# A change to a kernel

A Trainium2 kernel in Tile for eight cores. Each change is traced through the code before it is run; then its result is given, and at the end why.

## The inputs

From the reference program:

~~~python
D_MODEL = 1024
BATCH = 1
SEQ = 1024
DEPTH = 1
CHUNK = 64
Q_BLOCK = 128
N_HEADS_ATTN = 8
HEAD_DIM = 64
V_HEAD_DIM = 2 * HEAD_DIM
QK_WIDTH = N_HEADS_ATTN * 2 * HEAD_DIM
ATTN_WIDTH = N_HEADS_ATTN * V_HEAD_DIM
POOL_WINDOWS = (2, 4, 8, 16)
N_POOL_GROUPS = len(POOL_WINDOWS)
POOL_WIDTH = D_MODEL
POOL_GROUP_WIDTH = POOL_WIDTH // N_POOL_GROUPS
N_BRANCHES = 2
IN_WIDTH = 2 * QK_WIDTH + ATTN_WIDTH + POOL_WIDTH + N_BRANCHES * D_MODEL
D_FF = 4 * D_MODEL
NUM_BUCKETS = 32
MAX_DISTANCE = 128
NORM_EPS = 1e-6
SUBLN_EPS = 1e-5
NEG_INF = -1e30
kernel_name = "chunk_causal_diffattn_pool_gated_hybrid"
_drawn_inputs = setup_float32
def setup_float32(seed: int = 0) -> dict:
    key = jax.random.key(0)
    ks = jax.random.split(key, 20)
    f32 = jnp.float32
    nrm = lambda k, shape, s: jax.random.normal(k, shape, f32) * s
    return {
        "x": nrm(ks[0], (BATCH, SEQ, D_MODEL), 1.0),
        "ln_mix_g": 1.0 + nrm(ks[1], (DEPTH, D_MODEL), 0.02),
        "w_in": nrm(ks[2], (DEPTH, D_MODEL, IN_WIDTH), D_MODEL ** -0.5),
        "rel_bias_table": nrm(ks[3], (NUM_BUCKETS, N_HEADS_ATTN), 0.5),
        "lambda_q1": nrm(ks[4], (DEPTH, HEAD_DIM), 0.1),
        "lambda_k1": nrm(ks[5], (DEPTH, HEAD_DIM), 0.1),
        "lambda_q2": nrm(ks[6], (DEPTH, HEAD_DIM), 0.1),
        "lambda_k2": nrm(ks[7], (DEPTH, HEAD_DIM), 0.1),
        "subln_g": 1.0 + nrm(ks[8], (DEPTH, V_HEAD_DIM), 0.02),
        "w_proj_attn": nrm(ks[9], (DEPTH, ATTN_WIDTH, D_MODEL), ATTN_WIDTH ** -0.5),
        "w_pool_grp": nrm(ks[10], (DEPTH, N_POOL_GROUPS, POOL_GROUP_WIDTH, POOL_GROUP_WIDTH), POOL_GROUP_WIDTH ** -0.5),
        "pool_scale": 1.0 + nrm(ks[11], (DEPTH, POOL_WIDTH), 0.02),
        "w_proj_pool": nrm(ks[12], (DEPTH, POOL_WIDTH, D_MODEL), POOL_WIDTH ** -0.5),
        "w_out": nrm(ks[13], (DEPTH, D_MODEL, D_MODEL), D_MODEL ** -0.5),
        "ln_mlp_g": 1.0 + nrm(ks[14], (DEPTH, D_MODEL), 0.02),
        "w_mlp_up": nrm(ks[15], (DEPTH, D_MODEL, D_FF), D_MODEL ** -0.5),
        "w_mlp_down": nrm(ks[16], (DEPTH, D_FF, D_MODEL), D_FF ** -0.5),
        "ln_final_g": 1.0 + nrm(ks[17], (D_MODEL,), 0.02),
    }
def setup_float32(seed=0):
    import zlib
    import numpy as np
    out = dict(_drawn_inputs(seed))
    spreads = {}
    factors = {'ln_mix_g': 2.938,
     'lambda_k1': 4.504,
     'lambda_q2': 4.8,
     'subln_g': 53.491,
     'pool_scale': 17.472,
     'ln_mlp_g': 10.74,
     'ln_final_g': 8.198}
    for name, (base, spread) in spreads.items():
        noise = np.random.default_rng([zlib.crc32(name.encode()), seed]).standard_normal(out[name].shape)
        drawn = base * np.exp(spread * noise) if base else spread * noise
        out[name] = __import__('jax').numpy.asarray(drawn.astype(out[name].dtype))
    for name, factor in factors.items():
        out[name] = (out[name] * factor).astype(out[name].dtype)
    return out
def setup_inputs():
    return {k: jnp.asarray(v).astype(jnp.bfloat16) for k, v in setup_float32(0).items()}
~~~

## The kernel

This version passes the check below.

~~~python
import math
import numpy as np
import ml_dtypes
from concourse import mybir, bass
from concourse.libnrt import PhysicalAddress, get_dma_mask_from_physical, logical_to_physical_core_id
from concourse.kernels.custom_comms.operand import DstId, remote_transfer
BF = mybir.dt.bfloat16
F32 = mybir.dt.float32
ALU = mybir.AluOpType
ACTF = mybir.ActivationFunctionType
AX = mybir.AxisListType
GR = [list(range(8))]
P = 128
EPS = 1e-6
SUB_EPS = 1e-5
LAM_INIT = 0.8 - 0.6 * math.exp(-0.3 * 0)
def input_shard_spec():
    c = ("core_a", "core_b", "hbm")
    return {"rel_bias_table": (None, c)}
def _bucket(rel):
    nb, max_exact = 16, 8
    out = []
    for r in rel:
        n = abs(int(r))
        b = nb if r > 0 else 0
        if n < max_exact:
            out.append(b + n)
        else:
            v = np.log(np.float32(n) / np.float32(max_exact)) / np.float32(math.log(128 / max_exact)) * np.float32(nb - max_exact)
            out.append(b + min(max_exact + int(np.float32(v)), nb - 1))
    return out
def _onehot():
    rel = [n - 255 for n in range(384)]
    m = np.zeros((32, 384), np.float32)
    for n, b in enumerate(_bucket(rel)):
        m[b, n] += 1.0
        m[15, n] -= 1.0
    return m
def _band():
    t = np.zeros((8, 128, 4, 128), np.float32)
    tp, tt = np.meshgrid(np.arange(128), np.arange(128), indexing="ij")
    eye = np.eye(128, dtype=np.float32)
    for c in range(8):
        w = (2, 4, 8, 16)[c // 2]
        inside = (tt - tp >= 0) & (tt - tp < w)
        t[c, :, 0] = inside / w - eye
        t[c, :, 1] = (tt + 128 - tp < w) / w
        first = inside / np.minimum(tt + 1, w) - eye
        hi = first.astype(ml_dtypes.bfloat16).astype(np.float32)
        t[c, :, 2] = hi
        t[c, :, 3] = first - hi
    return t.reshape(8 * 128, 512).astype(ml_dtypes.bfloat16)
def _cores(arm):
    lg = arm.logical
    me = lg % 8
    node4 = arm.node_id_4 & 1
    phys = [logical_to_physical_core_id(lg - me + r, node4, trn_type="TRN2") for r in range(8)]
    return me, phys
def _a2a(tc, cc, sem, src, dst):
    for arm in tc.SwitchCoreId([mybir.EngineType.Pool], n=256):
        me, phys = _cores(arm)
        masks = [get_dma_mask_from_physical(phys[me], phys[r]) for r in range(8)]
        taken, tr = 0, []
        for r in sorted(range(8), key=lambda r: bin(masks[r]).count("1")):
            free = masks[r] & ~taken
            eng = [e for e in range(16) if free >> e & 1][:2]
            m = sum(1 << e for e in eng)
            taken |= m
            pa = PhysicalAddress.from_phys(phys[r])
            tr.append(remote_transfer(dst_ids=[DstId(rid=pa.rid, pnc=pa.pnc)], dma_engine_mask=m,
                                      remote_sem=cc.sems[sem].sem, src=src[:, r, :], dst=dst[:, me, :]))
        cc.remote_dma_fused(tr)
    cc.wait_inc(cc.sems[sem], 16, acquire=[dst[:]])
def _send0(tc, cc, sem, src, dst, waits=(), done=()):
    for arm in tc.SwitchCoreId([mybir.EngineType.Pool], n=256):
        me, phys = _cores(arm)
        m = get_dma_mask_from_physical(phys[me], phys[0])
        eng = [e for e in range(16) if m >> e & 1][:8]
        pa = PhysicalAddress.from_phys(phys[0])
        cc.remote_dma_fused([remote_transfer(dst_ids=[DstId(rid=pa.rid, pnc=pa.pnc)],
                                             dma_engine_mask=sum(1 << e for e in eng),
                                             remote_sem=cc.sems[sem].sem, src=src, dst=dst(me))],
                            local_sem=cc.sems[-1])
        if me == 0:
            for k, t in waits:
                cc.wait_inc(cc.sems[k], 64, acquire=[t[:]])
        if done:
            cc.wait_inc(cc.sems[-1], 8 * len(done), acquire_for_writing=list(done), block_collective=True)
def kernel(tc, ins, outs):
    nc = tc.nc
    out = outs[0]
    V, S, G, T, SP = nc.vector, nc.scalar, nc.gpsimd, nc.tensor, nc.sync
    ident_d = nc.inline_tensor(np.eye(128).astype(ml_dtypes.bfloat16), name="c_ident")
    flip_d = nc.inline_tensor(np.ascontiguousarray(np.eye(128)[::-1]).astype(ml_dtypes.bfloat16), name="c_flip")
    oh_d = nc.inline_tensor(_onehot().astype(ml_dtypes.bfloat16), name="c_onehot")
    band_d = nc.inline_tensor(_band(), name="c_band")
    x_d = ins["x"][0]
    win_d = ins["w_in"][0].rearrange("(k p) (s c) -> p k s c", p=P, s=6)
    with tc.sbuf_pool(name="keep", bufs=1) as kp, \
         tc.sbuf_pool(name="wts", bufs=13) as wp, \
         tc.sbuf_pool(name="work", bufs=2) as wk, \
         tc.sbuf_pool(name="small", bufs=4) as sp4, \
         tc.psum_pool(name="ps", bufs=2) as pp, \
         nc.allow_non_contiguous_dma(reason="small strided loads"), \
         nc.allow_low_precision(reason="bf16 operands"), \
         tc.manual_schedule():
        early = tc.sbuf_pool(name="early", bufs=1, side="right")
        ep = early.__enter__()
        xt = [ep.tile([P, 1024], BF, name=f"x{i}") for i in range(8)]
        win = [ep.tile([P, 8, P], BF, name=f"win{s}") for s in range(4)]
        wg = ep.tile([P, 8, 256], BF, name="wg")
        ident = kp.tile([P, P], BF, name="ident")
        flip = kp.tile([P, P], BF, name="flip")
        g1 = kp.tile([P, 8], BF, name="g1")
        tab = kp.tile([32, 1], BF, name="tab")
        oh = ep.tile([32, 384], BF, name="oh")
        for i in range(4):
            SP.dma_start(out=xt[i][:], in_=x_d[i * P:(i + 1) * P, :])
        G.dma_start(out=ident[:], in_=ident_d[:, :])
        G.dma_start(out=tab[:], in_=ins["rel_bias_table"][:, :])
        G.dma_start(out=oh[:], in_=oh_d[:, :])
        G.dma_start(out=g1[:], in_=ins["ln_mix_g"][0].rearrange("(k p) -> p k", p=P))
        G.dma_start(out=flip[:], in_=flip_d[:, :])
        pid = SP.partition_id()
        for s in range(3):
            SP.dma_start(out=win[s][:], in_=win_d[:, :, s, bass.ds(pid * P, P)])
        for i in range(4, 8):
            SP.dma_start(out=xt[i][:], in_=x_d[i * P:(i + 1) * P, :])
        warm = wk.tile([P, 1024], BF, name="at")
        V.memset(warm[:], 0.0)
        one = kp.tile([P, 1], F32, name="one")
        V.memset(one[:], 1.0)
        S.activation(out=one[:], in_=one[:], func=ACTF.Exp)
        def heat(n, cols=512):
            wps = pp.tile([P, 512], F32, name="mm")
            for _ in range(n):
                T.matmul(out=wps[:, :cols], lhsT=warm[:, 0:P], rhs=warm[:, :cols], start=True, stop=True)
        heat(12)
        bsb = kp.tile([1, 384], BF, name="bsb")
        hank = kp.tile([P, 256], BF, name="hank")
        bv = bsb[0:1, :]
        hsrc = bass.AP(tensor=bv.tensor, offset=bv.offset, ap=[[bv.ap[0][0], 1], [1, P], [1, 256]])
        def ld_hank():
            bps = pp.tile([P, 384], F32, name="mm")
            T.matmul(out=bps[0:1, :], lhsT=tab[:], rhs=oh[:], start=True, stop=True)
            S.copy(out=bsb[:], in_=bps[0:1, :])
            SP.dma_start(out=hank[:], in_=hsrc)
        mhalf = kp.tile([P, 1], F32, name="mhalf")
        V.memset(mhalf[:], -0.5)
        qz = ep.tile([P, 2, 1024], BF, name="qz")
        V.memset(qz[64:128, 0, :], 0.0)
        V.memset(qz[0:64, 1, :], 0.0)
        hT = ep.tile([P, 8, 1024], BF, name="hT")
        kT = ep.tile([P, 1024], BF, name="kT")
        vt = ep.tile([P, 8, P], BF, name="vt")
        ut = ep.tile([P, 8, P], BF, name="ut")
        ssq = kp.tile([P, 8, 2], F32, name="ssq")
        ms = kp.tile([P, 8], F32, name="ms")
        rs = kp.tile([P, 8], F32, name="rs")
        sqa = wk.tile([P, 1024], BF, name="p0")
        sqv = wk.tile([P, 1024], BF, name="p1")
        def stats(i):
            S.activation(out=sqa[:, 0:512], in_=xt[i][:, 0:512], func=ACTF.Square, scale=1.0 / 32, accum_out=ssq[:, i, 0:1])
            V.scalar_tensor_tensor(out=sqv[:, 0:512], in0=xt[i][:, 512:1024], scalar=1.0 / 1024, in1=xt[i][:, 512:1024], op0=ALU.mult, op1=ALU.mult, accum_out=ssq[:, i, 1:2])
        def rstd(i):
            V.scalar_tensor_tensor(out=ms[:, i:i + 1], in0=ssq[:, i, 0:1], scalar=EPS, in1=ssq[:, i, 1:2], op0=ALU.add, op1=ALU.add)
            G.tensor_tensor(out=rs[:, i:i + 1], in0=ms[:, i:i + 1], in1=mhalf[:], op=ALU.pow)
        def scale_x(i):
            V.tensor_scalar(out=xt[i][:], in0=xt[i][:], scalar1=rs[:, i:i + 1], scalar2=None, op0=ALU.mult)
        def trans(i, act):
            tp = pp.tile([P, 8, P], BF, name="tp")
            for k in range(8):
                T.transpose(out=tp[:, k, :], in_=xt[i][:, k * P:(k + 1) * P], identity=ident[:])
            if act:
                S.copy(out=hT[:, :, i * P:(i + 1) * P], in_=tp[:])
            else:
                V.tensor_copy(out=hT[:, :, i * P:(i + 1) * P], in_=tp[:])
        def fold(eng, w, c, k0=0, k1=8):
            eng.tensor_tensor(out=w[:, k0:k1, :], in0=w[:, k0:k1, :], in1=g1[:, k0:k1].unsqueeze(2).to_broadcast([P, k1 - k0, c]), op=ALU.mult)
        def pj(w, n):
            ps = pp.tile([P, 512], F32, name="mm")
            for k in range(8):
                T.matmul(out=ps[:], lhsT=w[:, k, :], rhs=hT[:, k, n * 512:(n + 1) * 512], start=(k == 0), stop=(k == 7))
            return ps
        def pj_q(n):
            sl = slice(n * 512, (n + 1) * 512)
            ps = pj(win[0], n)
            S.mul(out=qz[0:64, 0, sl], in_=ps[0:64, :], mul=0.125)
            S.mul(out=qz[64:128, 1, sl], in_=ps[64:128, :], mul=0.125)
        def pj_k(n):
            ps = pj(win[1], n)
            S.copy(out=kT[:, n * 512:(n + 1) * 512], in_=ps[:])
        def pj_tok(w, dst, n):
            ps = pp.tile([P, 4, P], F32, name="mm")
            for b in range(4):
                t0 = (n * 4 + b) * P
                for k in range(8):
                    T.matmul(out=ps[:, b, :], lhsT=hT[:, k, t0:t0 + P], rhs=w[:, k, :], start=(k == 0), stop=(k == 7))
            V.tensor_copy(out=dst[:, n * 4:(n + 1) * 4, :], in_=ps[:])
        stats(0)
        rstd(0)
        stats(1)
        rstd(1)
        scale_x(0)
        stats(2)
        rstd(2)
        scale_x(1)
        stats(3)
        trans(0, True)
        heat(1)
        rstd(3)
        scale_x(2)
        trans(1, False)
        scale_x(3)
        ld_hank()
        lamv = ep.tile([P, 4, 64], BF, name="lamv")
        for j, n in enumerate(("lambda_q1", "lambda_k1", "lambda_q2", "lambda_k2")):
            SP.dma_start(out=lamv[:, j, :], in_=ins[n][0].partition_broadcast(P))
        gsub = kp.tile([P, 1], BF, name="gsub")
        SP.dma_start(out=gsub[:], in_=ins["subln_g"][0].rearrange("(p o) -> p o", o=1))
        SP.dma_start(out=win[3][:], in_=win_d[:, :, 3, bass.ds(pid * P, P)])
        SP.dma_start(out=wg[:], in_=ins["w_in"][0].rearrange("(k p) c -> p k c", p=P)[:, :, bass.ds(pid * 256 + 4096, 256)])
        band = ep.tile([P, 4, P], BF, name="band")
        SP.dma_start(out=band[:], in_=band_d[bass.ds(pid * P, P), :].rearrange("p (a t) -> p a t", a=4))
        psc = kp.tile([P, 8], BF, name="psc")
        SP.dma_start(out=psc[:], in_=ins["pool_scale"][0].rearrange("(k p) -> p k", p=P))
        gm = kp.tile([P, 8], BF, name="gm")
        SP.dma_start(out=gm[:], in_=ins["ln_mlp_g"][0].rearrange("(k p) -> p k", p=P))
        wgrp = kp.tile([P, 4, 2, 256], BF, name="wgrp")
        SP.dma_start(out=wgrp[:], in_=ins["w_pool_grp"][0].rearrange("g (h p) d -> p g h d", p=P))
        xo = kp.tile([P, 1024], BF, name="xo")
        SP.dma_start(out=xo[:], in_=x_d[bass.ds(pid * P, P), :])
        gf = kp.tile([P, 1024], BF, name="gf")
        SP.dma_start(out=gf[:], in_=ins["ln_final_g"][:].partition_broadcast(P))
        def ld_cols(ap, j):
            return ap.rearrange("(k p) c -> p k c", p=P)[:, :, j * 512:(j + 1) * 512], [8, 512]
        def ld_rows(ap, j):
            return ap.rearrange("(k p) c -> p k c", p=P)[:, j * 4:(j + 1) * 4, :], [4, 1024]
        views = ([ld_cols(ins["w_proj_pool"][0], j) for j in range(2)] + [ld_cols(ins["w_proj_attn"][0], j) for j in range(2)]
                 + [ld_cols(ins["w_out"][0], j) for j in range(2)] + [ld_cols(ins["w_mlp_up"][0], j) for j in range(8)]
                 + [ld_rows(ins["w_mlp_down"][0], j) for j in range(8)])
        big = []
        def load(upto):
            first = len(big)
            for view, shape in views[first:upto]:
                t = wp.tile([P] + shape, BF, name="big")
                if first and len(big) == first:
                    G.memset(t[:, 0, 0:2], 0.0)
                SP.dma_start(out=t[:], in_=view)
                big.append(t)
        load(6)
        fold(G, win[0], P, 0, 4)
        fold(G, win[0], P, 4, 8)
        trans(2, True)
        heat(1)
        trans(3, False)
        fold(V, win[1], P)
        fold(G, win[2], P)
        for i in (4, 5):
            stats(i)
            rstd(i)
        pj_q(0)
        scale_x(4)
        scale_x(5)
        for i in (6, 7):
            stats(i)
            rstd(i)
        pj_k(0)
        trans(4, True)
        trans(5, False)
        lt = ep.tile([P, 64], F32, name="lt")
        ls = kp.tile([P, 2], F32, name="ls")
        for j in range(2):
            V.scalar_tensor_tensor(out=lt[:], in0=lamv[:, 2 * j, :], scalar=1.0, in1=lamv[:, 2 * j + 1, :], op0=ALU.mult, op1=ALU.mult, accum_out=ls[:, j:j + 1])
        V.memset(hank[64:128, 192:256], -1e30)
        le = kp.tile([P, 2], F32, name="le")
        S.activation(out=le[:], in_=ls[:], func=ACTF.Exp)
        scale_x(6)
        scale_x(7)
        pj_tok(win[2], vt, 0)
        fold(G, win[3], P)
        fold(G, wg, 256)
        nlam = kp.tile([P, 1], F32, name="nlam")
        V.scalar_tensor_tensor(out=nlam[:], in0=le[:, 1:2], scalar=-LAM_INIT, in1=le[:, 0:1], op0=ALU.add, op1=ALU.subtract)
        gsubf = kp.tile([P, 1], F32, name="gsubf")
        V.tensor_scalar(out=gsubf[:], in0=gsub[:], scalar1=1.0 - LAM_INIT, scalar2=None, op0=ALU.mult)
        srcz = kp.tile([P, 8, P], BF, name="srcz")
        dstz = kp.tile([P, 8, P], BF, name="dstz")
        srcg = kp.tile([P, 8, 256], BF, name="srcg")
        dstg = kp.tile([P, 8, 256], BF, name="dstg")
        oT = kp.tile([P, 8, P], BF, name="oT")
        def half_T(w, n, evac):
            box = []
            def u0():
                box.append(pp.tile([P, 512], F32, name="mm"))
                for k in range(4):
                    T.matmul(out=box[0][:], lhsT=w[:, k, :], rhs=hT[:, k, n * 512:(n + 1) * 512], start=(k == 0), stop=False)
            def u1():
                for k in range(4, 8):
                    T.matmul(out=box[0][:], lhsT=w[:, k, :], rhs=hT[:, k, n * 512:(n + 1) * 512], start=False, stop=(k == 7))
                return lambda: evac(box[0], n)
            return [(True, u0), (False, u1)]
        def half_tok(w, dst, n):
            box = []
            def part(b0):
                for b in (b0, b0 + 1):
                    t0 = (n * 4 + b) * P
                    for k in range(8):
                        T.matmul(out=box[0][:, b, :], lhsT=hT[:, k, t0:t0 + P], rhs=w[:, k, :], start=(k == 0), stop=(k == 7))
            def u0():
                box.append(pp.tile([P, 4, P], F32, name="mm"))
                part(0)
            def u1():
                part(2)
                return lambda: S.copy(out=dst[:, n * 4:(n + 1) * 4, :], in_=box[0][:])
            return [(True, u0), (False, u1)]
        def ev_q(ps, n):
            sl = slice(n * 512, (n + 1) * 512)
            S.mul(out=qz[0:64, 0, sl], in_=ps[0:64, :], mul=0.125)
            S.mul(out=qz[64:128, 1, sl], in_=ps[64:128, :], mul=0.125)
        def ev_k(ps, n):
            V.tensor_copy(out=kT[:, n * 512:(n + 1) * 512], in_=ps[:])
        def ev_g(j):
            def ev(ps, n):
                S.activation(out=srcg[:, n * 4:(n + 1) * 4, j * P:(j + 1) * P], in_=ps[:].rearrange("p (b t) -> p b t", t=P), func=ACTF.Tanh, scale=0.5)
            return ev
        def pj_z(n):
            def u():
                ps = pp.tile([P, 4, P], F32, name="mm")
                for b in range(4):
                    t = n * 4 + b
                    mats = [(t, 2), (t, 3)] if t == 0 else [(t, 0), (t - 1, 1)]
                    for e, (tb, m) in enumerate(mats):
                        T.matmul(out=ps[:, b, :], lhsT=ut[:, tb, :], rhs=band[:, m, :], start=(e == 0), stop=(e == 1))
                return lambda: S.copy(out=srcz[:, n * 4:(n + 1) * 4, :], in_=ps[:])
            return [(True, u)]
        zz = kp.tile([P, 8, P], BF, name="zz")
        def grp(h):
            def u():
                ps = pp.tile([P, 4, P], F32, name="mm")
                for q in range(4):
                    g, d = 2 * h + q // 2, q % 2
                    for e in range(2):
                        T.matmul(out=ps[:, q, :], lhsT=wgrp[:, g, e, d * P:(d + 1) * P], rhs=dstz[:, 2 * g + e, :], start=(e == 0), stop=(e == 1))
                return lambda: V.tensor_tensor(out=zz[:, 4 * h:4 * h + 4, :], in0=ps[:], in1=psc[:, 4 * h:4 * h + 4].unsqueeze(2).to_broadcast([P, 4, P]), op=ALU.mult)
            return [(True, u)]
        def gated(dst, h, ps, r0):
            V.scalar_tensor_tensor(out=dst.rearrange("p (a j) t -> p a (j t)", j=2), in0=dstg[:, r0 + 2 * h:r0 + 2 + 2 * h, :], scalar=1.0,
                                   in1=ps[:].rearrange("p (a j) t -> p a (j t)", j=2), op0=ALU.add, op1=ALU.mult)
        pmx = {}
        def half_P(h):
            def u0():
                pmx[h] = pp.tile([P, 4, P], F32, name="mm")
                proj_half(big[h], zz, pmx[h], 0, 2)
            def u1():
                proj_half(big[h], zz, pmx[h], 2, 4)
            return [(True, u0), (False, u1)]
        def proj_half(w, rhs, ps, b0=0, b1=4):
            for b in range(b0, b1):
                for k in range(8):
                    T.matmul(out=ps[:, b, :], lhsT=w[:, k, b * P:(b + 1) * P], rhs=rhs[:, k, :], start=(k == 0), stop=(k == 7))
        oR = kp.tile([P, 8, P], BF, name="oR")
        coll = tc.collective(replica_groups=GR, shared_outs=[dstz[:], dstg[:], oR[:]], sems=3)
        cc = coll.__enter__()
        st = {}
        def qk(i, c):
            L = (i + 1) * P
            if i not in st:
                st[i] = dict(nm=sp4.tile([P, 2], F32, name="nm"), l=sp4.tile([P, 2], F32, name="lsum"), p=[None, None], s=[None, None])
            sp = st[i]["s"][c] = pp.tile([P, 1024], F32, name="S")
            b0 = max(0, (i - 1) * P)
            for n0 in range(0, L, 512):
                n1 = min(n0 + 512, L)
                lo, hi = max(n0, b0), n1
                has_b = hi > lo
                T.matmul(out=sp[:, n0:n1], lhsT=qz[:, c, i * P:(i + 1) * P], rhs=kT[:, n0:n1], start=True, stop=not has_b)
                if has_b:
                    h0 = lo - (i - 1) * P
                    T.matmul(out=sp[:, lo:hi], lhsT=flip[:], rhs=hank[:, h0:h0 + hi - lo], start=False, stop=True)
        def mx(i, c):
            s = st[i]
            V.tensor_reduce(out=s["nm"][:, c:c + 1], in_=s["s"][c][:, :(i + 1) * P], op=ALU.max, axis=AX.X, negate=True)
        def ex(i, c):
            s, L = st[i], (i + 1) * P
            s["p"][c] = pt = wk.tile([P, 1024], BF, name=f"p{c}")
            S.activation(out=pt[:, :L], in_=s["s"][c][:, :L], func=ACTF.Exp, bias=s["nm"][:, c:c + 1], accum_out=s["l"][:, c:c + 1])
        def combine(i):
            s, L = st[i], (i + 1) * P
            r1 = sp4.tile([P, 1], F32, name="r1")
            V.reciprocal(out=r1[:], in_=s["l"][:, 1:2])
            sc = sp4.tile([P, 1], F32, name="sc")
            V.scalar_tensor_tensor(out=sc[:], in0=r1[:], scalar=nlam[:], in1=s["l"][:, 0:1], op0=ALU.mult, op1=ALU.mult)
            s["a"] = at = wk.tile([P, 1024], BF, name="at")
            V.scalar_tensor_tensor(out=at[:, :L], in0=s["p"][1][:, :L], scalar=sc[:], in1=s["p"][0][:, :L], op0=ALU.mult, op1=ALU.add)
        def turn(i):
            s = st[i]
            tp = pp.tile([P, 8, P], BF, name="tp")
            for j in range(i + 1):
                T.transpose(out=tp[:, j, :], in_=s["a"][:, j * P:(j + 1) * P], identity=ident[:])
            s["tp"] = tp
        def ev_aT(i):
            s = st[i]
            s["aT"] = aT = wk.tile([P, 8, P], BF, name="aT")
            S.copy(out=aT[:, :i + 1, :], in_=s["tp"][:, :i + 1, :])
        def pv(i):
            s = st[i]
            op = pp.tile([P, P], F32, name="tp")
            for j in range(i + 1):
                T.matmul(out=op[:], lhsT=s["aT"][:, j, :], rhs=vt[:, j, :], start=(j == 0), stop=(j == i))
            s["op"] = op
        def osq(i):
            s = st[i]
            s["oss"] = oss = sp4.tile([P, 1], F32, name="oss")
            oj = wk.tile([P, P], BF, name="oj")
            S.activation(out=oj[:], in_=s["op"][:], func=ACTF.Square, accum_out=oss[:])
        def onrm(i):
            s, oss = st[i], st[i]["oss"]
            e2 = sp4.tile([P, 1], F32, name="e2")
            V.tensor_scalar(out=e2[:], in0=s["l"][:, 0:1], scalar1=s["l"][:, 0:1], scalar2=SUB_EPS, op0=ALU.mult, op1=ALU.mult)
            om = sp4.tile([P, 1], F32, name="om")
            V.scalar_tensor_tensor(out=om[:], in0=oss[:], scalar=1.0 / P, in1=e2[:], op0=ALU.mult, op1=ALU.add)
            orr = sp4.tile([P, 1], F32, name="orr")
            G.tensor_tensor(out=orr[:], in0=om[:], in1=mhalf[:], op=ALU.pow)
            s["orr"] = orr
        def onorm(i):
            s = st[i]
            s["on"] = on = sp4.tile([P, P], BF, name="on")
            V.tensor_scalar(out=on[:], in0=s["op"][:], scalar1=s["orr"][:], scalar2=None, op0=ALU.mult)
        def oturn(i):
            s = st[i]
            tp2 = pp.tile([P, P], BF, name="tp")
            T.transpose(out=tp2[:], in_=s["on"][:], identity=ident[:])
            s["tp2"] = tp2
        def ev_oT(i):
            S.mul(out=oT[:, i, :], in_=st[i]["tp2"][:], mul=gsubf[:])
        units = (half_T(win[0], 1, ev_q) + half_T(win[1], 1, ev_k) + half_tok(win[3], ut, 1) + half_tok(win[2], vt, 1)
                 + pj_z(0) + pj_z(1) + half_T(wg[:, :, 0:P], 0, ev_g(0)) + half_T(wg[:, :, 0:P], 1, ev_g(0))
                 + half_T(wg[:, :, P:2 * P], 0, ev_g(1)) + half_T(wg[:, :, P:2 * P], 1, ev_g(1)))
        units += grp(0) + grp(1)
        units2 = [u for _, u in half_P(0) + half_P(1)]
        plan = {1: 4, 2: 3, 3: 4, 7: 3, 6: 2, 5: 2, 4: 1}
        pend = []
        def flush(n=0):
            while len(pend) > n:
                pend.pop(0)()
        def fill(n):
            for _ in range(n):
                opens, u = units.pop(0)
                if opens:
                    flush(1)
                e = u()
                if e:
                    pend.append(e)
        order = (1, 2, 3, 7, 6, 5, 4, 0)
        qk(1, 0)
        qk(1, 1)
        mx(1, 0)
        mx(1, 1)
        ex(1, 0)
        ex(1, 1)
        trans(6, True)
        trans(7, False)
        qk(2, 0)
        mx(2, 0)
        uu = half_tok(win[3], ut, 0)
        uu[0][1]()
        pend.append(uu[1][1]())
        ex(2, 0)
        for pos, i in enumerate(order[:7]):
            n = order[pos + 1]
            n2 = order[pos + 2] if pos < 6 else None
            prev = order[pos - 1] if pos > 0 else None
            prev2 = order[pos - 2] if pos > 1 else None
            qk(n, 1)
            if prev2 is not None:
                ev_oT(prev2)
            if prev is not None:
                pv(prev)
                osq(prev)
            flush()
            if n2 is not None:
                qk(n2, 0)
            else:
                fill(1)
            combine(i)
            if prev is not None:
                onrm(prev)
            mx(n, 1)
            turn(i)
            ev_aT(i)
            ex(n, 1)
            if prev is not None:
                onorm(prev)
            if i == 7:
                _a2a(tc, cc, 0, srcz, dstz)
                load(11)
            if i == 4:
                _a2a(tc, cc, 1, srcg, dstg)
                load(12)
            if n2 is not None:
                mx(n2, 0)
                ex(n2, 0)
            fill(plan[i])
            if prev is not None:
                oturn(prev)
            if n2 is not None:
                flush(1)
        assert not units
        pv(4)
        ev_oT(5)
        osq(4)
        combine(0)
        onrm(4)
        flush()
        turn(0)
        ev_aT(0)
        pv(0)
        osq(0)
        onorm(4)
        onrm(0)
        units2[0]()
        oturn(4)
        ev_oT(4)
        onorm(0)
        oturn(0)
        ev_oT(0)
        units2[1]()
        early.__exit__(None, None, None)
        lpool = tc.sbuf_pool(name="late", bufs=1, side="right", reuse_waits="tile")
        lp = lpool.__enter__()
        m1 = lp.tile([P, 8, P], F32, name="m1")
        _a2a(tc, cc, 2, oT, oR)
        coll.__exit__(None, None, None)
        load(22)
        units2[2]()
        units2[3]()
        gated(m1[:, 0:4, :], 0, pmx[0], 4)
        gated(m1[:, 4:8, :], 1, pmx[1], 4)
        hps = pp.tile([P, 512], F32, name="S")
        for _ in range(8):
            T.matmul(out=hps[:], lhsT=ident[:], rhs=zz[:, 0:4, :], start=True, stop=True)
        m2 = lp.tile([P, 8, P], F32, name="m2")
        mT = lp.tile([P, 8, P], BF, name="mT")
        for h in range(2):
            hs = slice(4 * h, 4 * h + 4)
            ps = pp.tile([P, 4, P], F32, name="mm")
            proj_half(big[2 + h], oR, ps)
            gated(m2[:, hs, :], h, ps, 0)
            V.tensor_tensor(out=mT[:, hs, :], in0=m2[:, hs, :], in1=m1[:, hs, :], op=ALU.add)
        x2 = lp.tile([P, 1024], F32, name="x2")
        x2b = lp.tile([P, 1024], BF, name="x2b")
        ss2 = kp.tile([P, 2], F32, name="ss2")
        h2T = lp.tile([P, 8, P], BF, name="h2T")
        sj = lp.tile([P, 1024], BF, name="sj")
        xp = [pp.tile([P, 512], F32, name="S") for _ in range(2)]
        for h in range(2):
            for k in range(4):
                T.matmul(out=xp[h][:], lhsT=mT[:, k, :], rhs=big[4 + h][:, k, :], start=(k == 0), stop=False)
        for h in range(2):
            for k in range(4, 8):
                T.matmul(out=xp[h][:], lhsT=mT[:, k, :], rhs=big[4 + h][:, k, :], start=False, stop=(k == 7))
        for h in range(2):
            hs = slice(h * 512, (h + 1) * 512)
            V.scalar_tensor_tensor(out=x2b[:, hs], in0=xp[h][:], scalar=0.5, in1=xo[:, hs], op0=ALU.mult, op1=ALU.add)
        for h in range(2):
            tp = pp.tile([P, 4, P], BF, name="tp")
            for k in range(4):
                T.transpose(out=tp[:, k, :], in_=x2b[:, (4 * h + k) * P:(4 * h + k + 1) * P], identity=ident[:])
            V.tensor_tensor(out=h2T[:, 4 * h:4 * h + 4, :], in0=tp[:], in1=gm[:, 4 * h:4 * h + 4].unsqueeze(2).to_broadcast([P, 4, P]), op=ALU.mult)
        for h in range(2):
            hs = slice(h * 512, (h + 1) * 512)
            V.scalar_tensor_tensor(out=x2[:, hs], in0=xp[h][:], scalar=0.5, in1=xo[:, hs], op0=ALU.mult, op1=ALU.add)
        actT = lp.tile([P, 32, P], BF, name="actT")
        def up(f, ps, k0, k1):
            for b in range(4):
                for k in range(k0, k1):
                    T.matmul(out=ps[:, b, :], lhsT=big[6 + f][:, k, b * P:(b + 1) * P], rhs=h2T[:, k, :], start=(k == 0 and b == 0), stop=(k == 7), skip_group_check=True)
        def act(f, ps):
            rl = wk.tile([P, 4, P], F32, name="p0")
            S.activation(out=rl[:], in_=ps[:], func=ACTF.Relu)
            V.tensor_tensor(out=actT[:, f * 4:f * 4 + 4, :], in0=rl[:], in1=rl[:], op=ALU.mult)
        ups = [pp.tile([P, 4, P], F32, name="mm") for _ in range(2)]
        for f in range(2):
            up(f, ups[f], 0, 4)
        for f in range(2):
            up(f, ups[f], 4, 8)
            act(f, ups[f])
        for h in range(2):
            hs = slice(h * 512, (h + 1) * 512)
            S.activation(out=sj[:, hs], in_=x2[:, hs], func=ACTF.Square, accum_out=ss2[:, h:h + 1])
        sm = kp.tile([P, 1], F32, name="sm")
        V.tensor_tensor(out=sm[:], in0=ss2[:, 0:1], in1=ss2[:, 1:2], op=ALU.add)
        sm2 = kp.tile([P, 1], F32, name="sm2")
        V.tensor_scalar(out=sm2[:], in0=sm[:], scalar1=1.0 / 1024, scalar2=EPS, op0=ALU.mult, op1=ALU.add)
        r2 = kp.tile([P, 1], F32, name="r2")
        V.reciprocal(out=r2[:], in_=sm2[:])
        for f in range(2, 8):
            ps = pp.tile([P, 4, P], F32, name="mm")
            up(f, ps, 0, 8)
            act(f, ps)
        fin = lp.tile([P, 8, 1024], BF, name="fin")
        G.memset(fin[:], 0.0)
        rr = lp.tile([P, 8, 1], F32, name="rr")
        G.memset(rr[:], 0.0)
        yd = [pp.tile([P, 512], F32, name="S") for _ in range(2)]
        yl = pp.tile([P, 256], F32, name="mm")
        pieces = [(yd[0][:], 0, 512), (yd[1][:, 0:256], 512, 768), (yl[:], 768, 1024)]
        def down(fb, p):
            acc, c0, c1 = pieces[p]
            T.matmul(out=acc, lhsT=actT[:, fb, :], rhs=big[14 + fb // 4][:, fb % 4, c0:c1], start=(fb == 0), stop=(fb == 31))
        for fb in range(16):
            for p in range(3):
                down(fb, p)
        for p in range(3):
            for fb in range(16, 32):
                down(fb, p)
        x3 = lp.tile([P, 1024], F32, name="x3")
        x3g = lp.tile([P, 1024], BF, name="x3g")
        ss3 = kp.tile([P, 4], F32, name="ss3")
        sm3 = kp.tile([P, 1], F32, name="sm3")
        sm4 = kp.tile([P, 1], F32, name="sm4")
        r3 = kp.tile([P, 1], F32, name="r3")
        with tc.collective(replica_groups=GR, shared_outs=[fin[:], rr[:]], sems=5) as cc:
            for p, (acc, c0, c1) in enumerate(pieces):
                V.scalar_tensor_tensor(out=x3[:, c0:c1], in0=acc, scalar=r2[:], in1=x2[:, c0:c1], op0=ALU.mult, op1=ALU.add)
                S.activation(out=sj[:, c0:c1], in_=x3[:, c0:c1], func=ACTF.Square, scale=1.0 / 32, accum_out=ss3[:, p:p + 1])
                V.tensor_tensor(out=x3g[:, c0:c1], in0=x3[:, c0:c1], in1=gf[:, c0:c1], op=ALU.mult)
                if p == 1:
                    V.scalar_tensor_tensor(out=sm3[:], in0=ss3[:, 0:1], scalar=EPS, in1=ss3[:, 1:2], op0=ALU.add, op1=ALU.add)
                _send0(tc, cc, p, x3g[:, c0:c1], lambda me, c0=c0, c1=c1: fin[:, me, c0:c1])
            V.tensor_tensor(out=sm4[:], in0=sm3[:], in1=ss3[:, 2:3], op=ALU.add)
            G.tensor_tensor(out=r3[:], in0=sm4[:], in1=mhalf[:], op=ALU.pow)
            _send0(tc, cc, 3, r3[:], lambda me: rr[:, me, :], [(0, fin), (1, fin), (2, fin), (3, rr)],
                   [x3g[:, 0:512], x3g[:, 512:768], x3g[:, 768:1024], r3[:]])
        for r in range(8):
            V.tensor_scalar(out=fin[:, r, :], in0=fin[:, r, :], scalar1=rr[:, r, :], scalar2=None, op0=ALU.mult)
            SP.dma_start(out=out[0][r * P:(r + 1) * P, :], in_=fin[:, r, :])
        lpool.__exit__(None, None, None)
~~~

## The check

Each version is built for the chip and then run in the instruction-level simulator with its race detector on. The run must end, and the outputs must be finite and agree with the reference within bounds. A version can fail by a data race, a semaphore race, a deadlock, NaN or inf, wrong values, a read of memory that it has not written, or a refusal by the build. The simulator fills memory that was never written with NaN and refuses most reads of bytes that still belong to an earlier tile. Tile gives a tile its slot at its first write; tiles of one tag take their slots in the order in which the code first writes them, while other ready work may be reordered; a deadlock over slots is found when the kernel is built. The race detector takes semaphore waits and drains, with what follows from them, as order. Queue order serves between TensorE's matmuls and transposes, except in the row-tile case below; on another engine it does not order a compute instruction's write after an earlier compute instruction's read, whatever the distance. It also counts as data races, when nothing orders them, two engines on one PSUM bank and 32-partition quadrant, reads included; two matmuls from different row tiles of one tiling mode into one bank and quadrant; and two Pool instructions in which different Q7 cores both read or both write the same 16 partitions, the cores being counted from each operand's start partition. A wait on an engine's compute instruction covers its earlier compute instructions. Most reads of SBUF or PSUM bytes last written under another tensor's name are refused, padding included.

## Change 1, to the kernel above

~~~diff
--- before.py
+++ after.py
@@ -286,8 +286,8 @@
         V.tensor_scalar(out=gsubf[:], in0=gsub[:], scalar1=1.0 - LAM_INIT, scalar2=None, op0=ALU.mult)
         srcz = kp.tile([P, 8, P], BF, name="srcz")
         dstz = kp.tile([P, 8, P], BF, name="dstz")
-        srcg = kp.tile([P, 8, 256], BF, name="srcg")
-        dstg = kp.tile([P, 8, 256], BF, name="dstg")
+        srcg = [kp.tile([P, 8, P], BF, name=f"srcg{j}") for j in range(2)]
+        dstg = [kp.tile([P, 8, P], BF, name=f"dstg{j}") for j in range(2)]
         oT = kp.tile([P, 8, P], BF, name="oT")
         def half_T(w, n, evac):
             box = []
@@ -319,10 +319,10 @@
             S.mul(out=qz[0:64, 0, sl], in_=ps[0:64, :], mul=0.125)
             S.mul(out=qz[64:128, 1, sl], in_=ps[64:128, :], mul=0.125)
         def ev_k(ps, n):
-            V.tensor_copy(out=kT[:, n * 512:(n + 1) * 512], in_=ps[:])
+            S.copy(out=kT[:, n * 512:(n + 1) * 512], in_=ps[:])
         def ev_g(j):
             def ev(ps, n):
-                S.activation(out=srcg[:, n * 4:(n + 1) * 4, j * P:(j + 1) * P], in_=ps[:].rearrange("p (b t) -> p b t", t=P), func=ACTF.Tanh, scale=0.5)
+                S.activation(out=srcg[j][:, n * 4:(n + 1) * 4, :], in_=ps[:].rearrange("p (b t) -> p b t", t=P), func=ACTF.Tanh, scale=0.5)
             return ev
         def pj_z(n):
             def u():
@@ -345,8 +345,9 @@
                 return lambda: V.tensor_tensor(out=zz[:, 4 * h:4 * h + 4, :], in0=ps[:], in1=psc[:, 4 * h:4 * h + 4].unsqueeze(2).to_broadcast([P, 4, P]), op=ALU.mult)
             return [(True, u)]
         def gated(dst, h, ps, r0):
-            V.scalar_tensor_tensor(out=dst.rearrange("p (a j) t -> p a (j t)", j=2), in0=dstg[:, r0 + 2 * h:r0 + 2 + 2 * h, :], scalar=1.0,
-                                   in1=ps[:].rearrange("p (a j) t -> p a (j t)", j=2), op0=ALU.add, op1=ALU.mult)
+            for j in range(2):
+                V.scalar_tensor_tensor(out=dst.rearrange("p (a j) t -> p a j t", j=2)[:, :, j, :], in0=dstg[j][:, r0 + 2 * h:r0 + 2 + 2 * h, :], scalar=1.0,
+                                       in1=ps[:].rearrange("p (a j) t -> p a j t", j=2)[:, :, j, :], op0=ALU.add, op1=ALU.mult)
         pmx = {}
         def half_P(h):
             def u0():
@@ -360,7 +361,7 @@
                 for k in range(8):
                     T.matmul(out=ps[:, b, :], lhsT=w[:, k, b * P:(b + 1) * P], rhs=rhs[:, k, :], start=(k == 0), stop=(k == 7))
         oR = kp.tile([P, 8, P], BF, name="oR")
-        coll = tc.collective(replica_groups=GR, shared_outs=[dstz[:], dstg[:], oR[:]], sems=3)
+        coll = tc.collective(replica_groups=GR, shared_outs=[dstz[:], dstg[0][:], dstg[1][:], oR[:]], sems=4)
         cc = coll.__enter__()
         st = {}
         def qk(i, c):
@@ -426,19 +427,18 @@
             s = st[i]
             s["on"] = on = sp4.tile([P, P], BF, name="on")
             V.tensor_scalar(out=on[:], in0=s["op"][:], scalar1=s["orr"][:], scalar2=None, op0=ALU.mult)
-        def oturn(i):
+        def oturn(i, tag="tp"):
             s = st[i]
-            tp2 = pp.tile([P, P], BF, name="tp")
+            tp2 = pp.tile([P, P], BF, name=tag)
             T.transpose(out=tp2[:], in_=s["on"][:], identity=ident[:])
             s["tp2"] = tp2
         def ev_oT(i):
             S.mul(out=oT[:, i, :], in_=st[i]["tp2"][:], mul=gsubf[:])
-        units = (half_T(win[0], 1, ev_q) + half_T(win[1], 1, ev_k) + half_tok(win[3], ut, 1) + half_tok(win[2], vt, 1)
-                 + pj_z(0) + pj_z(1) + half_T(wg[:, :, 0:P], 0, ev_g(0)) + half_T(wg[:, :, 0:P], 1, ev_g(0))
-                 + half_T(wg[:, :, P:2 * P], 0, ev_g(1)) + half_T(wg[:, :, P:2 * P], 1, ev_g(1)))
-        units += grp(0) + grp(1)
+        units = (half_T(win[0], 1, ev_q) + half_T(win[1], 1, ev_k) + pj_z(0) + half_tok(win[3], ut, 1) + half_tok(win[2], vt, 1)
+                 + pj_z(1) + half_T(wg[:, :, 0:P], 0, ev_g(0)) + half_T(wg[:, :, 0:P], 1, ev_g(0))
+                 + half_T(wg[:, :, P:2 * P], 0, ev_g(1)) + grp(0) + grp(1) + half_T(wg[:, :, P:2 * P], 1, ev_g(1)))
         units2 = [u for _, u in half_P(0) + half_P(1)]
-        plan = {1: 4, 2: 3, 3: 4, 7: 3, 6: 2, 5: 2, 4: 1}
+        plan = {1: 4, 2: 3, 3: 3, 7: 3, 6: 3, 5: 3}
         pend = []
         def flush(n=0):
             while len(pend) > n:
@@ -466,22 +466,18 @@
         uu[0][1]()
         pend.append(uu[1][1]())
         ex(2, 0)
-        for pos, i in enumerate(order[:7]):
-            n = order[pos + 1]
-            n2 = order[pos + 2] if pos < 6 else None
+        for pos, i in enumerate(order[:6]):
+            n, n2 = order[pos + 1], order[pos + 2]
             prev = order[pos - 1] if pos > 0 else None
             prev2 = order[pos - 2] if pos > 1 else None
             qk(n, 1)
+            flush()
             if prev2 is not None:
                 ev_oT(prev2)
             if prev is not None:
                 pv(prev)
                 osq(prev)
-            flush()
-            if n2 is not None:
-                qk(n2, 0)
-            else:
-                fill(1)
+            qk(n2, 0)
             combine(i)
             if prev is not None:
                 onrm(prev)
@@ -494,42 +490,54 @@
             if i == 7:
                 _a2a(tc, cc, 0, srcz, dstz)
                 load(11)
-            if i == 4:
-                _a2a(tc, cc, 1, srcg, dstg)
-                load(12)
-            if n2 is not None:
-                mx(n2, 0)
-                ex(n2, 0)
+            if i == 5:
+                _a2a(tc, cc, 1, srcg[0], dstg[0])
+            mx(n2, 0)
+            ex(n2, 0)
             fill(plan[i])
             if prev is not None:
                 oturn(prev)
-            if n2 is not None:
-                flush(1)
+            flush(1)
+        qk(0, 1)
+        ev_oT(6)
+        pv(5)
+        osq(5)
+        fill(1)
         assert not units
+        combine(4)
+        onrm(5)
+        mx(0, 1)
+        turn(4)
+        ex(0, 1)
+        ev_aT(4)
+        flush()
+        _a2a(tc, cc, 2, srcg[1], dstg[1])
+        load(12)
+        onorm(5)
+        combine(0)
+        units2[0]()
         pv(4)
-        ev_oT(5)
         osq(4)
-        combine(0)
-        onrm(4)
-        flush()
         turn(0)
         ev_aT(0)
+        oturn(5, "S")
         pv(0)
         osq(0)
+        ev_oT(5)
+        onrm(4)
+        onrm(0)
+        units2[1]()
         onorm(4)
-        onrm(0)
-        units2[0]()
-        oturn(4)
+        onorm(0)
+        oturn(4, "S")
         ev_oT(4)
-        onorm(0)
-        oturn(0)
+        oturn(0, "S")
         ev_oT(0)
-        units2[1]()
         early.__exit__(None, None, None)
         lpool = tc.sbuf_pool(name="late", bufs=1, side="right", reuse_waits="tile")
         lp = lpool.__enter__()
         m1 = lp.tile([P, 8, P], F32, name="m1")
-        _a2a(tc, cc, 2, oT, oR)
+        _a2a(tc, cc, 3, oT, oR)
         coll.__exit__(None, None, None)
         load(22)
         units2[2]()
~~~

### Trace

1. Hunks in order.
   - `srcg`, `dstg` become lists of two `[P, 8, P]` bf16 tiles (tags srcg0/1, dstg0/1).
   - `ev_k` evacuates with `S.copy`; `ev_g(j)` writes all of `srcg[j]`'s half n.
   - `gated` issues two strided `V.scalar_tensor_tensor`, one per j.
   - The collective lists four outputs, with `sems=4`.
   - `oturn` takes a PSUM tag, "tp" or "S".
   - `units` and `plan` are reordered; `pj_z(0)` is earlier, and `grp` precedes the last gate unit.
   - The loop runs six trips; `flush()` moves ahead of `ev_oT`/`pv`.
   - The seventh trip becomes a straight tail with exchanges 1, 2 and 3.

2. Unit count: 2+2+1+2+2+1+2+2+2+1+1+2 = 20. The plan gives 4+3+3+3+3+3 = 19, and the tail's `fill(1)` takes the last. `assert not units` holds, and `plan[4]` is never looked up because `order[:6]` stops at 5.

3. First trips. Does `pj_z(0)` read `ut` too early?
   - The pending `ut` half 0 copy is emitted by trip i=1's `flush()`. Trip 1 then fills q u0,u1 and k u0,u1, and `flush(1)` emits the q evacuation.
   - Trip i=2 emits `qk(3,1)` (first halves only), then `flush()` emits k, then `qk(7, 0)`, which needs the second halves of `qz` and `kT`. Both are written by then.
   - Trip 2 fills `pj_z(0)`, which reads ut 0..3 only, then ut half 1. Its write is emitted at the top of trip 3.
   - Trip 3 fills vt half 1, then `pj_z(1)`, which reads ut 3..7, all written. `vt` half 1 is emitted at the end of trip 3, before `pv(7)` in trip 6.

4. Does exchange 0 send a complete `srcz`? z(0) is emitted at the end of trip 2, z(1) by the `flush()` opening trip 7, and `_a2a(tc, cc, 0, srcz, dstz)` comes later in trip 7. It does.

5. Later fills.
   - Trip 7: g0n0 u0,u1 and g0n1 u0. Trip 6's flush emits g0n0; then g0n1 u1 and g1n0 u0,u1, and `flush(1)` emits g0n1.
   - Trip 5's flush emits g1n0. So `_a2a(tc, cc, 1, srcg[0], dstg[0])` follows both halves of `srcg[0]`.
   - Trip 5 fills grp0, grp1 and g1n1 u0; g1n1's opening `flush(1)` emits grp0's evacuation.
   - In the tail, `fill(1)` runs g1n1 u1; `flush()` emits grp1 and g1n1; then exchange 2 sends `srcg[1]`, also complete.
   - `grp` reads `dstz`, acquired by exchange 0's wait in trip 7.

6. Slots of "mm", two banks, called A and B: q A, k B, z0 A, ut1 B, vt1 A, z1 B, g0n0 A, g0n1 B, g1n0 A, grp0 B, grp1 A, g1n1 B. Each reuse needs the evacuation two tiles back:
   - z0 needs q (end of trip 1); ut1 needs k (top of trip 2); vt1 needs z0; z1 needs ut1 (top of trip 3); g0n0 needs vt1.
   - g0n1 needs z1 (top of trip 7); g1n0 needs g0n0 (top of trip 6); grp0 needs g0n1; grp1 needs g1n0; g1n1 needs grp0.
   - `pmx[0]` then needs grp1 and `pmx[1]` needs g1n1, both emitted in the tail's flush before `units2[0]`.
   
   No allocation precedes its release in code order.

7. Slots of "tp". Trip 5: op6 A, turn5 B, tp2_6 A (after `onorm(6)`). Tail: `ev_oT(6)` frees A; `pv(5)` takes B, freed by `ev_aT(5)`; `turn(4)` takes A; `onorm(5)` frees B; `pv(4)` takes B; `turn(0)` takes A after `ev_aT(4)`; `pv(0)` takes A after `ev_aT(0)`. Every release is earlier. With `oturn(5)` left on "tp", `pv(0)` would have competed; the "S" tag avoids that.

8. Does `oturn(5, "S")` land on live scores? The last S tiles are (4,0), (4,1), (0,0), (0,1).
   - (0,0) follows `ex(4,0)` of trip 6; (0,1) follows `ex(4,1)` of trip 5.
   - tp2_5 takes (0,0)'s slot after `ex(0,0)` of trip 5; tp2_4 takes (0,1)'s after `ex(0, 1)` in the tail; tp2_0 takes tp2_5's after `ev_oT(5)`. `hps` follows `ev_oT(4)`.
   - The tile is 256 bytes in a 4 KiB slot, wholly written by the transpose and wholly read. The Trainium skill's PSUM page says a 2-byte transpose overwrites and puts elements in place for unit-step even runs on 4-byte boundaries; 128 elements meets that.

9. SBUF rotation. "at": at4 follows at6, at0 follows at5 (turned in trip 5). "aT": aT4 follows `pv(6)`, aT0 follows `pv(5)`. "p1": `ex(0,1)` reuses p1 of 5, read by `combine(5)`; "p0" likewise. lsum of 0, the eighth, takes the fourth's (block 7), whose last reader `onrm(7)` is in trip 6. The size of `srcg` plus `dstg` is unchanged: 2·4 KiB against 4·2 KiB.

10. Coverage of blocks. `ev_oT` runs for 1, 2, 3, 7 in trips 2-prev order (7 in trip 5), then 6, 5, 4, 0 in the tail. `combine` and `pv` cover all eight as well. For block 0 in the tail: `ex(0,1)` precedes `combine(0)`, then `turn(0)`, `ev_aT(0)`, `pv(0)`, `osq(0)`, `onrm(0)`, `onorm(0)`, `oturn`, `ev_oT`. `oT` is complete before exchange 3.

11. Can Pool's waits form a cycle between cores? `_a2a` issues its sends, then waits 16 on its own semaphore.
    - Exchange 1's source needs only gate units preceding it, which need no later Pool work.
    - Exchange 2 needs grp1's slot chain and g1n1. T reaches g1n1 u1 after `oturn(6)` and `pv(5)`; `onorm(6)` uses a Pool pow issued before exchange 1. `onrm(5)`'s pow lies between exchanges 1 and 2 and needs only `osq(5)`.
    - ACT's g1n1 Tanh follows `ex(0,1)` and `ev_aT(4)`, fed by V's `combine(4)`, `mx(0,1)`; none waits for exchange 2. The pows for 4 and 0 come after it, and their consumers too.
    
    Every send is reachable, so no cycle. Semaphore indices 0..3 fit `sems=4`, one exchange each, so no wait can be met by another exchange's increments.

12. `load(12)` now follows exchange 2: big[11] is the twelfth of 13 slots, so its memset waits on no release. `load(22)` stays in its place relative to `units2[2]`, and its slot chain has the same readers, with `units2[0]` and `units2[1]` still before it.

13. `gated` values. The old index was dst block 4h+2a+j from `dstg[:, r0+2h+a, j*P+t]`. The new one reads `dstg[j][:, r0+2h+a, t]` into the same block. Operands are `[P, 2, 128]`, one PSUM input, SBUF output; the skill's PSUM page permits one tensor input from PSUM to VectorE. Both j together write all four blocks of each half of `m1` and `m2` before use. Rows 4..7 are read for `m1` and 0..3 for `m2`, as sent by the eight cores; exchanges 1 and 2 both acquire them first.

14. `S.copy` for `ev_k` reads PSUM and writes bf16 SBUF, legal on ScalarE. Moving `flush()` earlier keeps producers ahead of readers. `early.__exit__` follows the last `vt`, `kT` and `wg` reads (`pv(0)`, `qk(0,1)`, g1n1), so late tiles are released by emitted readers.

15. Weighing: unit counts, evacuations, slot rotations, exchange order and gate indexing all close. The riskiest access is the bf16 transpose into a score slot, `oturn(4, "S")`, closed by `ex(0, 1)` emitted earlier in the tail. Residual risk is the builder's handling of a fourth exchange inside one collective, which the code shown does not limit. The forecast is a pass.

Verdict before the run: it passes the check (chance of passing: 88 in 100).

### Result

The version passed the check.

## Why change 1 passed

A near version deadlocked:

~~~text
concourse.bass_interp.DeadlockException: Deadlock detected!
Tile tp_1795 (needed by I-1796, InstMatmult from kernel.py::410) is waiting for a slot of tag 'tp' (without tag= or offset=, a tile's tag is its name) of pool 'ps' (bufs=2); all of that tag's slots are held by tp_1780, tp_1793.
If the tiles on a line above must be live at the same time, raise bufs= for their tag or give some of them another tag.
Core 0, ins I-1799, InstActivation from kernel.py::416 deadlocked waiting for instruction I-1796, InstMatmult from kernel.py::410 to complete in instruction I-1799
[cut]
~~~

From that version to this one:

~~~diff
--- before.py
+++ after.py
@@ -428,7 +428,7 @@
             s["on"] = on = sp4.tile([P, P], BF, name="on")
             V.tensor_scalar(out=on[:], in0=s["op"][:], scalar1=s["orr"][:], scalar2=None, op0=ALU.mult)
-        def oturn(i):
+        def oturn(i, tag="tp"):
             s = st[i]
-            tp2 = pp.tile([P, P], BF, name="tp")
+            tp2 = pp.tile([P, P], BF, name=tag)
             T.transpose(out=tp2[:], in_=s["on"][:], identity=ident[:])
             s["tp2"] = tp2
@@ -521,5 +521,5 @@
         turn(0)
         ev_aT(0)
-        oturn(5)
+        oturn(5, "S")
         pv(0)
         osq(0)
@@ -530,7 +530,7 @@
         onorm(4)
         onorm(0)
-        oturn(4)
+        oturn(4, "S")
         ev_oT(4)
-        oturn(0)
+        oturn(0, "S")
         ev_oT(0)
         early.__exit__(None, None, None)
~~~

The riskiest place is the tail's use of the two "tp" slots of `pp`, and `oturn(5, "S")` keeps it right. In the code, `pv(5)` and `turn(4)` take the two slots. `pv(4)` reuses the one that `onorm(5)` releases, and `turn(0)` reuses the one that `ev_aT(4)` releases. After `ev_aT(0)` only the accumulator of `pv(4)` is still held, until `onorm(4)`. So `pv(0)` finds a slot.

The near version ran `oturn(5)` on "tp" between `ev_aT(0)` and `pv(0)`, and that took the free slot. Its message says that tp_1795, needed by a matmul, waits while tp_1780 and tp_1793 hold both slots: likely `pv(0)` against the accumulator of `pv(4)` and the transpose of block 5. The blocked activation is likely `osq(0)`. The releases, `onorm(4)` and `ev_oT(5)`, stand after `pv(0)` in the code, `ev_oT(5)` stands behind `osq(0)` on ScalarE, and `onorm(4)` stands behind `onrm(0)`, which reads the sum of `osq(0)`, on VectorE. The deciding rule, from the message and the check's slot rule, is that a first write needs a free slot of its tag.

In the passing version the block 5 transpose takes the "S" slot that `ex(0, 0)` releases in the last loop trip.

On a chip. No chip run of this version is shown, and a pass in the simulator leaves that open.

The trace in hindsight. The forecast was right. Steps 7 and 8 decided it: step 7 names the competition of `oturn(5)` with `pv(0)`, and step 8 shows that the "S" slots are free.

Step 11 is false in "issues its sends, then waits 16 on its own semaphore": in `_a2a`, `cc.wait_inc` lacks `block_collective=True`, so it executes nothing and holds no engine. Later reads and writes of the acquired destination wait. Its finding of no cycle stands. Step 1 is false in placing exchange 1 in the tail: `_a2a(tc, cc, 1, srcg[0], dstg[0])` stands inside the loop, under `if i == 5:`, as step 5 has it; only exchanges 2 and 3 are in the tail.

The unit count of 20 against 19 plus 1, the slot orders and the sizes recount correctly. The result settles the doubt in step 15: the builder takes a fourth exchange inside one collective.

To carry over. When a tail is reordered over a two-slot PSUM tag, list that tag's tiles in code order and check that one slot's last reader stands before each new first write. A short transpose placed between two accumulators may need another tag.
